# Tensor-engine scheduling around the second layer's router: when token tile 0's logits are issued, and where filler matmuls run before the expert jobs

A Trainium2 kernel in raw Bass, reviewed for correctness before it was run.

## The reference

~~~python
import math
import jax, jax.numpy as jnp
from jax import lax
import numpy as np
D_MODEL = 1024
BATCH = 1
SEQ = 256
DEPTH = 2
CHUNK = 64
D_MIX = D_MODEL
D_LRU = D_MIX // 2
LRU_BLOCKS = 8
LRU_BLOCK = D_LRU // LRU_BLOCKS
CONV_WIDTH = 4
LRU_C = 8.0
D_ATTN = D_MIX - D_LRU
HEAD_DIM = 64
N_Q_HEADS = D_ATTN // HEAD_DIM
N_KV_HEADS = 2
Q_PER_KV = N_Q_HEADS // N_KV_HEADS
D_KV = N_KV_HEADS * HEAD_DIM
WINDOW = 128
WINDOW_CHUNKS = WINDOW // CHUNK
BAND = WINDOW_CHUNKS * CHUNK
ROT_DIM = HEAD_DIM // 4
ROPE_THETA = 500000.0
MASK_VALUE = -1e30
OFF_GATE = D_LRU
OFF_Q = 2 * D_LRU
OFF_K = OFF_Q + D_ATTN
OFF_V = OFF_K + D_KV
D_IN = OFF_V + D_KV
D_FF = 2816
N_EXPERTS = 8
TOP_K = 2
D_FF_EXPERT = 2816
MOE_BLOCK = 256
N_DENSE = (DEPTH + 1) // 2
N_MOE = DEPTH // 2
DEEPNORM_ALPHA = (2 * DEPTH) ** 0.25
DEEPNORM_BETA = (8 * DEPTH) ** -0.25
LN_EPS = 1e-5
kernel_name = 'hybrid_rglru_swa_moe_deepnorm'
F32 = jnp.float32
def layer_norm(x, g, b):
    xf = x.astype(F32)
    mu = jnp.mean(xf, axis=-1, keepdims=True)
    var = jnp.mean(jnp.square(xf - mu), axis=-1, keepdims=True)
    return ((xf - mu) * lax.rsqrt(var + LN_EPS) * g.astype(F32) + b.astype(F32)).astype(x.dtype)
def causal_depthwise_conv(u, w, b):
    y = lax.conv_general_dilated(u, w[:, None, :].astype(u.dtype), window_strides=(1,),
                                 padding=[(CONV_WIDTH - 1, 0)],
                                 dimension_numbers=('NWC', 'WIO', 'NWC'),
                                 feature_group_count=u.shape[-1])
    return y + b.astype(u.dtype)
def rg_lru(u, wa, ba, wx, bx, lam):
    B, S, _ = u.shape
    uf = u.astype(F32)
    ub = uf.reshape(B, S, LRU_BLOCKS, LRU_BLOCK)
    r = jax.nn.sigmoid(jnp.einsum('bshi,hij->bshj', ub, wa.astype(F32)).reshape(B, S, D_LRU) + ba.astype(F32))
    i = jax.nn.sigmoid(jnp.einsum('bshi,hij->bshj', ub, wx.astype(F32)).reshape(B, S, D_LRU) + bx.astype(F32))
    log_a = -LRU_C * r * jax.nn.softplus(-lam.astype(F32))
    a = jnp.exp(log_a)
    b = jnp.sqrt(-jnp.expm1(2.0 * log_a)) * (i * uf)
    def combine(c1, c2):
        a1, b1 = c1
        a2, b2 = c2
        return a1 * a2, a2 * b1 + b2
    _, h = lax.associative_scan(combine, (a, b), axis=1)
    return h.astype(u.dtype)
def rope_partial(t, cos, sin):
    half = ROT_DIM // 2
    c = cos[None, :, None, :].astype(t.dtype)
    s = sin[None, :, None, :].astype(t.dtype)
    t1 = t[..., :half]
    t2 = t[..., half:ROT_DIM]
    return jnp.concatenate([t1 * c - t2 * s, t2 * c + t1 * s, t[..., ROT_DIM:]], axis=-1)
def chunk_window_attention(q, k, v, sink):
    B, S = q.shape[:2]
    nc = S // CHUNK
    qc = q.reshape(B, nc, CHUNK, N_KV_HEADS, Q_PER_KV, HEAD_DIM)
    def band(t):
        t = t.reshape(B, nc, CHUNK, N_KV_HEADS, HEAD_DIM)
        tp = jnp.pad(t, ((0, 0), (WINDOW_CHUNKS - 1, 0), (0, 0), (0, 0), (0, 0)))
        return jnp.concatenate([tp[:, j:j + nc] for j in range(WINDOW_CHUNKS)], axis=2)
    kb = band(k)
    vb = band(v)
    scores = jnp.einsum('bcqgrd,bckgd->bcgrqk', qc, kb).astype(F32) * (1.0 / math.sqrt(HEAD_DIM))
    key_chunk = (jnp.arange(nc)[:, None] - (WINDOW_CHUNKS - 1)
                 + (jnp.arange(BAND) // CHUNK)[None, :])
    valid = (key_chunk >= 0)[None, :, None, None, None, :]
    scores = jnp.where(valid, scores, MASK_VALUE)
    sk = sink.astype(F32).reshape(1, 1, N_KV_HEADS, Q_PER_KV, 1, 1)
    m = jnp.maximum(jnp.max(scores, axis=-1, keepdims=True), sk)
    p = jnp.exp(scores - m)
    p = p / (jnp.sum(p, axis=-1, keepdims=True) + jnp.exp(sk - m))
    out = jnp.einsum('bcgrqk,bckgd->bcqgrd', p.astype(v.dtype), vb)
    return out.reshape(B, S, N_Q_HEADS * HEAD_DIM)
def hybrid_mixer(x, w_in, conv_w, conv_b, wa, ba, wx, bx, lam, sink, w_out, cos, sin):
    B, S, _ = x.shape
    proj = x @ w_in
    u = proj[..., :OFF_GATE]
    gate = proj[..., OFF_GATE:OFF_Q]
    q = proj[..., OFF_Q:OFF_K].reshape(B, S, N_Q_HEADS, HEAD_DIM)
    k = proj[..., OFF_K:OFF_V].reshape(B, S, N_KV_HEADS, HEAD_DIM)
    v = proj[..., OFF_V:].reshape(B, S, N_KV_HEADS, HEAD_DIM)
    y_lru = jax.nn.gelu(gate) * rg_lru(causal_depthwise_conv(u, conv_w, conv_b), wa, ba, wx, bx, lam)
    y_attn = chunk_window_attention(rope_partial(q, cos, sin), rope_partial(k, cos, sin), v, sink)
    return jnp.concatenate([y_lru, y_attn], axis=-1) @ w_out
def swiglu(x, wg, wu, wd):
    return (jax.nn.silu(x @ wg) * (x @ wu)) @ wd
def moe_swiglu(x, router_w, router_b, wg, wu, wd):
    B, S, D = x.shape
    n_tok = B * S
    n_assign = n_tok * TOP_K
    n_blocks = n_assign // MOE_BLOCK + N_EXPERTS
    n_rows = n_blocks * MOE_BLOCK
    xt = x.reshape(n_tok, D)
    logits = xt.astype(F32) @ router_w.astype(F32) + router_b.astype(F32)
    top_logit, top_idx = lax.top_k(logits, TOP_K)
    top_w = jax.nn.softmax(top_logit, axis=-1)
    e_flat = top_idx.reshape(-1)
    tok_flat = jnp.arange(n_assign, dtype=jnp.int32) // TOP_K
    w_flat = top_w.reshape(-1)
    order = jnp.argsort(e_flat)
    e_sorted = e_flat[order]
    tok_sorted = tok_flat[order]
    w_sorted = w_flat[order]
    counts = jnp.sum(jax.nn.one_hot(e_flat, N_EXPERTS, dtype=jnp.int32), axis=0)
    starts = jnp.cumsum(counts) - counts
    padded = (counts + MOE_BLOCK - 1) // MOE_BLOCK * MOE_BLOCK
    pstarts = jnp.cumsum(padded) - padded
    pends = pstarts + padded
    dest = pstarts[e_sorted] + jnp.arange(n_assign, dtype=jnp.int32) - starts[e_sorted]
    row_tok = jnp.zeros((n_rows,), jnp.int32).at[dest].set(tok_sorted)
    row_w = jnp.zeros((n_rows,), F32).at[dest].set(w_sorted)
    block_start = jnp.arange(n_blocks, dtype=jnp.int32) * MOE_BLOCK
    block_e = jnp.minimum(jnp.sum(block_start[:, None] >= pends[None, :], axis=1), N_EXPERTS - 1)
    def expert_block(args):
        tok, w, e = args
        xb = xt[tok]
        h = jax.nn.silu(xb @ wg[e]) * (xb @ wu[e])
        return (h @ wd[e]).astype(F32) * w[:, None]
    y = lax.map(expert_block, (row_tok.reshape(n_blocks, MOE_BLOCK),
                               row_w.reshape(n_blocks, MOE_BLOCK), block_e))
    out = jnp.zeros((n_tok, D), F32).at[row_tok].add(y.reshape(n_rows, D))
    return out.astype(x.dtype).reshape(B, S, D)
def setup_inputs(seed: int = 0) -> dict:
    key = jax.random.key(seed)
    ks = jax.random.split(key, 24)
    def nrm(k, shape, scale):
        return jax.random.normal(k, shape, F32) * scale
    x = nrm(ks[0], (BATCH, SEQ, D_MODEL), 1.0)
    ln1_g = 1.0 + nrm(ks[1], (DEPTH, D_MODEL), 0.02)
    ln1_b = nrm(ks[2], (DEPTH, D_MODEL), 0.02)
    w_in = nrm(ks[3], (DEPTH, D_MODEL, D_IN), D_MODEL ** -0.5)
    w_in = w_in.at[..., OFF_V:].multiply(DEEPNORM_BETA)
    conv_w = nrm(ks[4], (DEPTH, CONV_WIDTH, D_LRU), CONV_WIDTH ** -0.5)
    conv_b = nrm(ks[5], (DEPTH, D_LRU), 0.02)
    lru_wa = nrm(ks[6], (DEPTH, LRU_BLOCKS, LRU_BLOCK, LRU_BLOCK), LRU_BLOCK ** -0.5)
    lru_ba = nrm(ks[7], (DEPTH, D_LRU), 0.02)
    lru_wx = nrm(ks[8], (DEPTH, LRU_BLOCKS, LRU_BLOCK, LRU_BLOCK), LRU_BLOCK ** -0.5)
    lru_bx = nrm(ks[9], (DEPTH, D_LRU), 0.02)
    a_c = jax.random.uniform(ks[10], (DEPTH, D_LRU), F32, 0.9, 0.999)
    sig = a_c ** (1.0 / LRU_C)
    lru_lambda = jnp.log(sig) - jnp.log1p(-sig)
    attn_sink = nrm(ks[11], (DEPTH, N_Q_HEADS), 0.5)
    w_out = nrm(ks[12], (DEPTH, D_MIX, D_MODEL), D_MIX ** -0.5 * DEEPNORM_BETA)
    ln2_g = 1.0 + nrm(ks[13], (DEPTH, D_MODEL), 0.02)
    ln2_b = nrm(ks[14], (DEPTH, D_MODEL), 0.02)
    ffn_w_gate = nrm(ks[15], (N_DENSE, D_MODEL, D_FF), D_MODEL ** -0.5)
    ffn_w_up = nrm(ks[16], (N_DENSE, D_MODEL, D_FF), D_MODEL ** -0.5)
    ffn_w_down = nrm(ks[17], (N_DENSE, D_FF, D_MODEL), D_FF ** -0.5 * DEEPNORM_BETA)
    router_w = nrm(ks[18], (N_MOE, D_MODEL, N_EXPERTS), D_MODEL ** -0.5)
    router_b = nrm(ks[19], (N_MOE, N_EXPERTS), 0.01)
    exp_w_gate = nrm(ks[20], (N_MOE, N_EXPERTS, D_MODEL, D_FF_EXPERT), D_MODEL ** -0.5)
    exp_w_up = nrm(ks[21], (N_MOE, N_EXPERTS, D_MODEL, D_FF_EXPERT), D_MODEL ** -0.5)
    exp_w_down = nrm(ks[22], (N_MOE, N_EXPERTS, D_FF_EXPERT, D_MODEL), D_FF_EXPERT ** -0.5 * DEEPNORM_BETA)
    return {'x': x, 'ln1_g': ln1_g, 'ln1_b': ln1_b, 'w_in': w_in, 'conv_w': conv_w, 'conv_b': conv_b,
            'lru_wa': lru_wa, 'lru_ba': lru_ba, 'lru_wx': lru_wx, 'lru_bx': lru_bx, 'lru_lambda': lru_lambda,
            'attn_sink': attn_sink, 'w_out': w_out, 'ln2_g': ln2_g, 'ln2_b': ln2_b,
            'ffn_w_gate': ffn_w_gate, 'ffn_w_up': ffn_w_up, 'ffn_w_down': ffn_w_down,
            'router_w': router_w, 'router_b': router_b,
            'exp_w_gate': exp_w_gate, 'exp_w_up': exp_w_up, 'exp_w_down': exp_w_down}
def reference(x, ln1_g, ln1_b, w_in, conv_w, conv_b, lru_wa, lru_ba, lru_wx, lru_bx, lru_lambda,
              attn_sink, w_out, ln2_g, ln2_b, ffn_w_gate, ffn_w_up, ffn_w_down,
              router_w, router_b, exp_w_gate, exp_w_up, exp_w_down):
    S = x.shape[1]
    pos = jnp.arange(S, dtype=F32)
    inv_freq = ROPE_THETA ** (-jnp.arange(0, ROT_DIM, 2, dtype=F32) / ROT_DIM)
    ang = pos[:, None] * inv_freq[None, :]
    cos = jnp.cos(ang)
    sin = jnp.sin(ang)
    for l in range(DEPTH):
        mix = hybrid_mixer(x, w_in[l], conv_w[l], conv_b[l], lru_wa[l], lru_ba[l], lru_wx[l], lru_bx[l],
                           lru_lambda[l], attn_sink[l], w_out[l], cos, sin)
        x = layer_norm(DEEPNORM_ALPHA * x + mix, ln1_g[l], ln1_b[l])
        if l % 2 == 0:
            j = l // 2
            ffn = swiglu(x, ffn_w_gate[j], ffn_w_up[j], ffn_w_down[j])
        else:
            j = l // 2
            ffn = moe_swiglu(x, router_w[j], router_b[j], exp_w_gate[j], exp_w_up[j], exp_w_down[j])
        x = layer_norm(DEEPNORM_ALPHA * x + ffn, ln2_g[l], ln2_b[l])
    return x
_drawn_inputs = setup_inputs
def setup_inputs(seed=0):
    import zlib
    import numpy as np
    out = dict(_drawn_inputs(seed))
    spreads = {}
    factors = {'lru_ba': 34.864, 'lru_bx': 39.525, 'attn_sink': 29.456, 'router_b': 8.0}
    for name, (base, spread) in spreads.items():
        noise = np.random.default_rng([zlib.crc32(name.encode()), seed]).standard_normal(out[name].shape)
        drawn = base * np.exp(spread * noise) if base else spread * noise
        out[name] = __import__('jax').numpy.asarray(drawn.astype(out[name].dtype))
    for name, factor in factors.items():
        out[name] = (out[name] * factor).astype(out[name].dtype)
    return out
~~~

## The kernel before

This version passed the check below.

Parts that the change does not touch are left out, as marked.

~~~python
from contextlib import ExitStack
import numpy as np
import concourse.bass as bass
from concourse import mybir
F32 = mybir.dt.float32
F32R = mybir.dt.float32r
I32 = mybir.dt.int32
U32 = mybir.dt.uint32
ALU = mybir.AluOpType
ACT = mybir.ActivationFunctionType
AX = mybir.AxisListType.X
P = 128
T = 256
NT = T // P
D = 1024
KT = D // P
DEPTH = 2
DLRU = 512
CT = DLRU // P
TAPS = 4
HD = 64
NH = 8
NKV = 2
CH = 64
ROT = 16
F = 2816
FC = 256
NCH = F // FC
NE = 8
ALPHA = float((2 * DEPTH) ** 0.25)
EPS = 1e-5
BIG = 1.0e6
PW = 2048
RING = 11
FREE = 5
RAW = RING + FREE
SLOTS = RAW + 1
SEQ = [*range(RING, RAW), *range(RING), RAW]
SPLIT = 3
HW = PW // 2
MIXP = 11
FFP = 3 * NCH
STREAM = 2 * MIXP + FFP
NPIECE = STREAM + NE * FFP
FFORDER = [("A", 0), ("B", 0)]
for _c in range(1, NCH):
    FFORDER += [("A", _c), ("B", _c), ("D", _c - 1)]
FFORDER += [("D", NCH - 1)]
STEP = {kc: i for i, kc in enumerate(FFORDER)}
H_AT = {STEP[("B", c)] + 1: c for c in range(NCH)}
T_AFTER = {(STEP[("A", 1)] if c == 0 else STEP[("D", c - 1)]): c for c in range(NCH - 1)}
HT_AT = {i + 1: c for i, c in T_AFTER.items()}
T_MID = STEP[("D", NCH - 2)]
SCAT_AFTER = {3: 0, 9: 1}
ACC_AT = {4: (0, 0), 7: (0, 1), 10: (1, 0), 13: (1, 1)}
ST_AFTER = 10
ST_AT = 11
S_AT = 14
GATHER_AFTER = {17: 0, 20: 1}
XG_AT = FFP - 1
XR_AT = 18
XG_WIDE_AT = 23
WIDE = 128
NARROW = 64
CLASSES = "WNWNWNWN"
NJ = len(CLASSES)
EVENT = {0: 0, 1: 1, 3: 2, 4: 3, 5: 4}
PAIR = {0: (1, 3), 4: (5, 7)}
MADE_IN = {J: made for made, two in PAIR.items() for J in two}
GAIN_AT = {3: (0, 0), 6: (0, 1), 9: (1, 0), 12: (1, 1)}
XH_AT = {7: 0, 13: 1}
ACC0_AT = {16: 0, 19: 1}
def pairs_before(event):
    return event - 3 if not isinstance(event, int) or event >= len(EVENT) else sum(EVENT[J] < event for J in PAIR)
EXTRA = 8
LAST_SPARE = max(range(RAW, NJ * FFP, SLOTS)) - (NJ - 1) * FFP
assert LAST_SPARE >= 0
FIRST = NE - 1
FIRST_S_AT = 22
FIRST_XR_AT = 26
FIRST_GATHER_AFTER = {25: 0, 28: 1}
NTAB = NJ + EXTRA + 1
def piece_of(m):
    J, i = divmod(m, FFP)
    return CLASSES[J], J // 2, i
def home(J, i):
    if isinstance(J, int):
        r, at = divmod(J * FFP + i, SLOTS)
        s = SEQ[at]
        return s, 16 * (r + 1 + (STREAM // RING if s < RING else 0))
    s = i % RING
    loads = len(range(SEQ.index(s), NJ * FFP, SLOTS))
    return s, J * (16 * FFP // RING) + 16 * (STREAM // RING + loads - NJ * FFP // RING + i // RING + 1)
def place(p):
    if p < STREAM:
        return p % RING, 16 * (p // RING + 1)
    return home(0, p - STREAM)
WARM = {"start": 8, "x1": 5, "mixer": 0, "dense": 0, "slots": 1}
POOL_PIECES = (MIXP + 1, MIXP + FFP + 1)
RTW = 3 * P + KT * NE + NE + 2 * KT
CHANW = TAPS * CT + 4 * CT
PARW = CHANW + 2 * NH
class Steps:
    def __init__(self, eng, sem):
        self.eng, self.sem, self.base, self.k = eng, sem, 0, 0
    def link(self, ins):
        self.mark(ins)
        self.settle()
    def mark(self, ins):
        self.k += 1
        ins.then_inc(self.sem, 1)
    def settle(self):
        self.eng.wait_ge(self.sem, self.base + self.k)
def build(nc, W, x_d, par_d, wbd_d, gb_d, cst_d, rt_d, out_d):
    with ExitStack() as ctx:
        def sb(name, shape, dt=F32):
            return ctx.enter_context(nc.sbuf_tensor(name, shape, dt))
        def sem(name):
            return ctx.enter_context(nc.semaphore(name))
        raw, low = [], []
        for s in range(RAW):
            with nc.sbuf_tensor(f"raw{s}", [P, PW], F32) as raw_piece:
                raw.append(raw_piece)
            low.append(sb(f"low{s}", [P, PW], F32R))
        whi = sb("whi", [P, SPLIT, PW], F32R)
        with nc.sbuf_tensor("x", [P, NT, D], F32) as x:
            pass
        xl = sb("xl", [P, NT, D], F32R)
        with nc.sbuf_tensor("ah", [P, KT * T], F32R) as ah:
            pass
        xgh = sb("xgh", [P, KT, P], F32R)
        xg = sb("xg", [P, KT, 2 * NARROW])
        with nc.sbuf_tensor("al", [P, KT * T], F32R) as al:
            pass
        xgl = sb("xgl", [P, KT, P], F32R)
        hT = sb("hT", [P, 2, P])
        al_rest = sb("al_rest", [P, 768])
        hth = sb("hth", [P, NT, FC], F32R)
        htl = sb("htl", [P, NT, FC], F32R)
        ident = sb("ident", [P, P])
        par = sb("par", [P, DEPTH, PARW])
        cs = sb("cs", [P, NT, 2, ROT])
        nsp = sb("nsp", [P, 5, DEPTH, CT])
        sm = sb("sm", [P, 5, 16])
        bnst = sb("bnst", [P, NT, 2, 6])
        mv = sb("mv", [P, NT, 2])
        rstd = sb("rstd", [P, NT])
        eps = sb("eps", [P, 1])
        extra_i = sb("extra_i", [P, 1], I32)
        jobs_i = sb("jobs_i", [P, NTAB], I32)
        junk = sb("junk", [P, 11])
        with nc.sbuf_tensor("scr", [P, 10384], F32) as scr:
            pass
        rtab = sb("rtab", [P, RTW])
        msc = sb("msc", [P, 256])
        S = sb("S", [P, NT, P], F32R)
        ST = sb("ST", [P, NT, P], F32R)
        he = sb("he", [P, FC])
        with nc.sbuf_tensor("yl", [P, D], F32R) as yl:
            pass
        xr = sb("xr", [P, D])
        with nc.sbuf_tensor("xT", [P, KT, T], F32) as xT:
            pass
        xh = sb("xh", [P, NT, D], F32R)
        tabs = sb("tabs", [P, 688])
        yh = sb("yh", [P, D], F32R)
        acc = sb("acc", [P, NT, D])
        with nc.sbuf_tensor("spare", [P, PW], F32) as spare:
            pass
        low_spare = sb("low_spare", [P, PW], F32R)
        gbx = spare[:, :].rearrange("p (a n) -> p a n", a=2)
        xTh = ah[:, :].rearrange("p (k t) -> p k t", k=KT)
        xTl = al[:, :].rearrange("p (k t) -> p k t", k=KT)
        def region(first, n, pat=None, **kw):
            r = scr[:, first:first + n]
            return r.rearrange(pat, **kw) if pat else r
        wbd = region(0, 1024, pat="p (g c n) -> p g c n", g=2, c=CT)
        avec = region(0, 1024, pat="p (c t) -> p c t", c=CT)
        up = region(1024, 1040, pat="p (c t) -> p c t", c=CT)
        tmp = region(1024, 1024, pat="p (c t) -> p c t", c=CT)
        uc = region(2064, 1024, pat="p (c t) -> p c t", c=CT)
        ri = region(3088, 2048, pat="p (g c t) -> p g c t", g=2, c=CT)
        pt = region(3088, 2048, pat="p (b r q) -> p b r q", b=4, r=4)
        gel = region(5136, 1024, pat="p (c t) -> p c t", c=CT)
        qkv = region(6160, 1536, pat="p (t n) -> p t n", t=NT)
        kd = region(7696, 512, pat="p (t g n) -> p t g n", t=NT, g=NKV)
        pr = region(6160, 2048, pat="p (b r k) -> p b r k", b=4, r=4)
        gb = region(6160, 2048, pat="p (a n) -> p a n", a=2)
        qT = region(8208, 1024, pat="p (r t) -> p r t", r=4)
        ropa = region(8208, 320, pat="p (t h n) -> p t h n", t=NT, h=10)
        ropb = region(8528, 320, pat="p (t h n) -> p t h n", t=NT, h=10)
        kT = region(9232, 640, pat="p (g t) -> p g t", g=NKV)
        vo = region(9872, 256, pat="p (t n) -> p t n", t=NT)
# ... lines 194 to 238 left out
        bank = ctx.enter_context(nc.psum_tensor("bank", [P, 8, 512], F32))
# ... lines 240 to 360 left out
        SB = (0, 1, 7, 6)
        LB = (6, 7, 0, 1)
# ... lines 363 to 421 left out
        def _(pool):
# ... lines 423 to 431 left out
            def job_tables():
# ... lines 433 to 435 left out
                G = nc.gpsimd
# ... lines 437 to 530 left out
        def _(pe):
# ... lines 532 to 549 left out
            quiet = htl[:, :, :].rearrange("p t n -> p (t n)")
            def keep_warm(n, b, src=ah[:, 4 * T:4 * T + 512]):
                for _ in range(n):
                    nc.tensor.matmul(bank[:, b, :], src[:, 0:P], src, start=True, stop=True)
            def split_ready(ph, t, g):
                pe.wait_ge(xTl_rdy, 4 * ph + 2 * t + g + 1)
            def three(out, sh, sl, mh, ml, first, last):
                nc.tensor.matmul(out, sh, mh, start=first, stop=False, skip_group_check=True)
                nc.tensor.matmul(out, sh, ml, start=False, stop=False, skip_group_check=True)
                return nc.tensor.matmul(out, sl, mh, start=False, stop=last, skip_group_check=True)
            def mixer(l):
                p0 = l * (MIXP + FFP)
                def wslot(p):
# ... lines 563 to 602 left out
                if l == 0:
                    pe.wait_ge(warm_rdy, 1)
                    keep_warm(WARM["start"], 6, quiet)
                else:
                    keep_warm(WARM["dense"], 6)
                if l == 0:
                    transpose_x(0, 0)
                    keep_warm(WARM["x1"], 5, quiet)
                    queries(0, 0, range(2))
                    transpose_x(0, 1)
# ... lines 613 to 647 left out
                channels(p0 + 6, 6)
                pe.wait_ge(qT_sb, 3 * (l + 1))
                for t in range(NT):
                    if t:
                        pe.wait_ge(gelu_rdy, 2 * (l + 1))
                    q = 2 * t
                    for r in range(4):
                        g = r // 2
                        for s in range(2):
                            d = slice(s * HD, (s + 1) * HD)
                            nc.tensor.matmul(bank[0:64, SB[2 * t + s], r * P:r * P + 64],
                                             qT[d, r, q * CH:(q + 1) * CH], kT[d, g, (q + 1) * CH:(q + 2) * CH],
                                             start=True, stop=True)
                        for s in range(2):
                            d = slice(s * HD, (s + 1) * HD)
                            last = nc.tensor.matmul(bank[64:128, SB[2 * t + s], r * P:(r + 1) * P],
                                                    qT[d, r, (q + 1) * CH:(q + 2) * CH],
                                                    kT[d, g, (q + 1) * CH:(q + 3) * CH], start=True, stop=True)
                            if r == 3 and t == 0:
                                last.then_inc(s_ps, 1)
                        if t:
                            for s in range(2):
                                d = slice(s * HD, (s + 1) * HD)
                                last = nc.tensor.matmul(bank[0:64, SB[2 * t + s], r * P + 64:(r + 1) * P],
                                                        qT[d, r, q * CH:(q + 1) * CH], kT[d, g, q * CH:(q + 1) * CH],
                                                        start=True, stop=True)
                                if r == 3:
                                    last.then_inc(s_ps, 1)
                pe.wait_ge(gelu_rdy, 2 * l + 1)
                pe.wait_ge(yl_rdy, 4 * l + 1)
                for t in range(NT):
                    down(p0 + 7, heads(0), True, False, t)
                def second(k, t, ns=(0, 1)):
                    piece(p0 + 8, k)
                    last = downmm((p0 + 8) % SPLIT, low_of(p0 + 8), k, heads(1)(t, k), False, False, t, ns)
                    if t == NT - 1 and 1 in ns:
                        last.then_inc(used, 1)
                def turn_p(b):
                    pe.wait_ge(p_rdy, 4 * l + b + 1)
                    for r in range(4):
                        last = nc.tensor.transpose(bank[:, SB[b], r * P:(r + 1) * P], pr[:, b, r, :], ident[:])
                    last.then_inc(pt_ps, 1)
                pe.wait_ge(yl_rdy, 4 * l + 2)
                second(0, 0)
                second(0, 1)
                second(1, 0)
                turn_p(0)
                turn_p(1)
                second(1, 1, (0,))
                turn_p(2)
                turn_p(3)
                for g in range(NKV):
                    for t in range(NT):
                        if g == 0:
                            pe.wait_ge(pt2_sb if t else pt_sb, 2 * l + 2)
                        for half, v in ((0, ve), (1, vo)):
                            for s in range(2):
                                dst = bank[s * HD:(s + 1) * HD, g, :].rearrange("p (r t) -> p r t", r=2)
                                c0 = t * P + half * CH
                                last = nc.tensor.matmul(dst[:, :, c0:c0 + CH], v[:, t, g * HD:(g + 1) * HD],
                                                        pt[:, 2 * t + s, 2 * g:2 * g + 2, half * CH:(half + 1) * CH],
                                                        start=True, stop=True)
                    last.then_inc(o_ps, 1)
                second(1, 1, (1,))
                for t in range(NT):
                    pe.wait_ge(res_rdy, 4 * l + 2 * t + 2)
                    for j in range(2, 4):
                        pe.wait_ge(yl_rdy, 4 * l + j + 1)
                        if j == 3 and l == DEPTH - 1:
                            if t:
                                transpose_x(2 * DEPTH - 1, 0)
                            down_last(p0 + 10, heads(j), t, 2 * l)
                        else:
                            down(p0 + 7 + j, heads(j), False, j == 3, t)
            def down(p, act_t, first, last_piece, t):
                for k in range(2):
                    piece(p, k)
                    last = downmm(p % SPLIT, low_of(p), k, act_t(t, k), first and k == 0, last_piece and k == 1, t)
                    if t == NT - 1:
                        last.then_inc(used, 1)
                if last_piece and t == 0:
                    last.then_inc(y_ps, 1)
            def down_last(p, act_t, t, ph):
                order = [(0, 0), (0, 1), (1, 0), (1, 1)] if t or ph == 1 else [(0, 0), (1, 0), (0, 1), (1, 1)]
                for n, k in order:
                    if n == 0:
                        piece(p, k)
                    last = downmm(p % SPLIT, low_of(p), k, act_t(t, k), False, k == 1, t, (n,))
                    if t == NT - 1 and n == 1:
                        last.then_inc(used, 1)
                    elif k == 1:
                        last.then_inc(y_ps, 1)
                    if t == NT - 1 and ph == 1 and (n, k) in ((0, 1), (1, 0)):
                        transpose_x(ph + 1, 0, (n,))
                    elif t == NT - 1 and (n, k) == (0, 1):
                        logits(0, (0,))
                        column_sums()
                    elif t == NT - 1 and (n, k) == (1, 0):
                        transpose_x(ph + 1, 1, (0,))
            def downmm(slot, wlow, k, parts, st, en, t, ns=(0, 1)):
                sh, sl = parts
                wh = whi[:, slot, k * HW:(k + 1) * HW]
                wl = wlow[:, k * HW:(k + 1) * HW]
                for n in ns:
                    nc.tensor.matmul(bank[:, 2 + 2 * t + n, :], sh, wh[:, n * 512:(n + 1) * 512], start=st, stop=False,
                                     skip_group_check=True)
                for n in ns:
                    nc.tensor.matmul(bank[:, 2 + 2 * t + n, :], sh, wl[:, n * 512:(n + 1) * 512], start=False,
                                     stop=False, skip_group_check=True)
                for n in ns:
                    last = nc.tensor.matmul(bank[:, 2 + 2 * t + n, :], sl, wh[:, n * 512:(n + 1) * 512], start=False,
                                            stop=en, skip_group_check=True)
                return last
            def gate_up(slot, wlow, half, k, th, tl, t, b):
                wh = whi[:, slot, k * 512:(k + 1) * 512]
                wl = wlow[:, k * 512:(k + 1) * 512]
                kk = 4 * half + k
                return three(bank[:, b, :], th[:, kk, t * P:(t + 1) * P], tl[:, kk, t * P:(t + 1) * P],
                             wh, wl, kk == 0, kk == KT - 1)
            def first_products(i, slot, wlow):
                for k in range(4):
                    if k % 2 == 0:
                        pe.wait_ge(lo_rdy, 2 * (STREAM + i) + k // 2 + 1)
                    if i == 0:
                        pe.wait_ge(xg0_rdy, k + 1)
                    elif k == 0:
                        pe.wait_ge(xgh_rdy, 1)
                    nc.tensor.matmul(bank[:, 0, :], xgh[:, 4 * i + k, :], whi[:, slot, k * 512:(k + 1) * 512],
                                     start=i == 0 and k == 0, stop=False, skip_group_check=True)
                    nc.tensor.matmul(bank[:, 0, :], xgh[:, 4 * i + k, :], wlow[:, k * 512:(k + 1) * 512], start=False,
                                     stop=False, skip_group_check=True)
                pe.wait_ge(xgl_rdy, i + 1)
                for k in range(4):
                    last = nc.tensor.matmul(bank[:, 0, :], xgl[:, 4 * i + k, :], whi[:, slot, k * 512:(k + 1) * 512],
                                            start=False, stop=i == 1 and k == 3, skip_group_check=True)
                    if k % 2:
                        last.then_inc(used, 1)
            def transpose_h(src, nt):
                for t in range(nt):
                    for k in range(2):
                        last = nc.tensor.transpose(bank[:, 6 + t, k * P:(k + 1) * P], src(t, k), ident[:])
                last.then_inc(hT_ps, 1)
            def dense():
                def gate_up_tile(i, half, t):
                    for k in range(4):
                        if k % 2 == 0:
                            piece(MIXP + i, k // 2)
                        last = gate_up((MIXP + i) % SPLIT, low_of(MIXP + i), half, k, xTh, xTl, t, t)
                        if i == 1 and t == 0:
                            if k == 1:
                                transpose_x(1, 1)
                            if k == 3:
                                last.then_inc(gu0_ps, 1)
                        if i == STEP[("B", NCH - 1)] and t == 0 and k == 3:
                            last.then_inc(gu0_ps, 1)
                        if t == NT - 1 and k % 2:
                            last.then_inc(used, 1)
                def turn_h(c):
                    pe.wait_ge(h_rdy, NT * (c + 1))
                    if c:
                        pe.wait_ge(hTl_rdy, c)
                    transpose_h(lambda t, k: hs[:, t, k * P:(k + 1) * P], NT)
                keep_warm(WARM["mixer"], 6)
                for t in range(NT):
                    if t == 0:
                        transpose_x(1, t)
                    for half in range(2):
                        split_ready(1, t, half)
                        gate_up_tile(half, half, t)
                for i, (kind, c) in enumerate(FFORDER[:T_MID]):
                    if i < 2:
                        continue
                    for t in range(NT):
                        if kind == "D":
                            if t == 0:
                                pe.wait_ge(hTl_rdy, c + 1)
                                if c == 0:
                                    pe.wait_ge(seed_rdy, 2 * NT)
                            hh, hl = hbuf[c % 2]
                            down(MIXP + i, lambda t, k: (hh[:, t, k * P:(k + 1) * P], hl[:, t, k * P:(k + 1) * P]),
                                 False, False, t)
                        else:
                            if kind == "A":
                                pe.wait_ge(h_rdy, NT * (c - 1) + t + 1)
                            gate_up_tile(i, "AB".index(kind), t)
                    if i in T_AFTER:
                        turn_h(T_AFTER[i])
                def part(c):
                    hh, hl = hbuf[c % 2]
                    return lambda t, k: (hh[:, t, k * P:(k + 1) * P], hl[:, t, k * P:(k + 1) * P])
                def half(p, k, c, t):
# ... lines 839 to 860 left out
            def gather_first(t, b, ks=range(4)):
# ... lines 862 to 867 left out
                if t == NT - 1:
                    last.then_inc(xg0_ps, 1)
            def logits(t, groups):
                for g in groups:
                    pe.wait_ge(xTa_rdy, 2 * t + g + 1)
# ... lines 873 to 940 left out
                    if t == 0:
                        pe.wait_ge(yl_sb, J)
                        pe.wait_ge(st_sb, J)
                    else:
                        pe.wait_ge(acc_rdy, J * 4 - 2)
                    if wide_before:
                        scatter_wide(t, 0, 4)
                        scatter_wide(t, 1, 5)
                    else:
                        scatter_narrow(t)
                if i == ST_AFTER:
                    pe.wait_ge(S_rdy, J + 1)
                    for t in range(NT):
                        if wide:
                            last = nc.tensor.transpose(bank[:, 7, t * P:(t + 1) * P], S[:, t, :].bitcast(F32), ident[:])
                        else:
                            for n in range(2):
                                last = nc.tensor.matmul(bank[n * NARROW:(n + 1) * NARROW, 7, t * P:(t + 1) * P],
                                                        S[:, t, 0:NARROW].bitcast(F32), ident[:], start=True, stop=True)
                    last.then_inc(st_ps, 1)
                halves = FIRST_GATHER_AFTER if first else GATHER_AFTER
                if i in halves and isinstance(J, int) and J in EVENT:
                    if halves[i] == 0:
                        if not first:
                            pe.wait_ge(acc_rdy, J * 4)
                        pe.wait_ge(S_rdy, J + 2)
                        gather_rows()
                    else:
                        turn_rows(EVENT[J])
            def wide_job(J, n, first):
                def turn_h(c):
                    pe.wait_ge(h_rdy, NT * NCH + J * NCH + c + 1)
                    transpose_h(lambda t, k: he[:, k * P:(k + 1) * P], 1)
                for i, (kind, c) in enumerate(FFORDER):
                    slot = (STREAM + n * FFP + i) % SPLIT
                    wl = low_slot(home(J, i)[0])
                    if first and i < 2:
                        first_products(i, slot, wl)
                        if i == 0:
                            counts()
                        continue
                    for h in range(2):
                        pe.wait_ge(lo_rdy, 2 * (STREAM + n * FFP + i) + h + 1)
                        if kind == "D":
                            if h == 0:
                                if c == 0:
                                    if first:
                                        pe.wait_ge(cnt_rdy, 1)
                                    else:
                                        pe.wait_ge(yl_sb, J)
                                pe.wait_ge(hTl_rdy, NCH + n * NCH + c + 1)
                            last = downmm(slot, wl, h, (hth[:, c % 2, h * P:(h + 1) * P], htl[:, c % 2, h * P:(h + 1) * P]),
                                          c == 0 and h == 0, c == NCH - 1 and h == 1, 0)
                        else:
                            if c == 0 and h == 0:
                                pe.wait_ge(xgl_rdy, 2 * n + "AB".index(kind) + 1)
                            for k in (2 * h, 2 * h + 1):
                                last = gate_up(slot, wl, "AB".index(kind), k, xgh, xgl, 0, c % 2)
                        last.then_inc(used, 1)
                        if i == T_MID and h == 0:
                            turn_h(NCH - 1)
                    if i in T_AFTER:
                        turn_h(T_AFTER[i])
                    between(i, J, True, False, first)
            def narrow_job(J, n, wide_before, event, at):
                if not wide_before:
                    pe.wait_ge(acc_rdy, (J - 1) * 4)
                    pe.wait_ge(S_rdy, J + 1)
                    gather_rows()
                    turn_rows(event)
                def turn_h(c):
                    pe.wait_ge(h_rdy, J * NCH + (NT * NCH + c + 1))
                    for n in range(2):
                        last = nc.tensor.matmul(bank[n * NARROW:(n + 1) * NARROW, 6, 0:P],
                                                he[:, n * NARROW:(n + 1) * NARROW], ident[:], start=True, stop=True)
                    last.then_inc(hT_ps, 1)
                for i, (kind, c) in enumerate(FFORDER):
                    slot, there = home(J, i)
                    pe.wait_ge(raw_in[slot], there)
                    for h in range(2):
                        if kind == "D" and h == 0:
                            if c == 0:
                                pe.wait_ge(yl_sb, J)
                            pe.wait_ge(hT_sb, n * NCH + (c + 1))
                        if kind != "D" and c == 0 and h == 0:
                            pe.wait_ge(xg_sb, 2 * pairs_before(event) + 2)
                        last = narrow_piece(kind, c, slot, h, at)
                        if h:
                            last.then_inc(freed, 1)
                        if i == T_MID and h == 0:
                            turn_h(NCH - 1)
                    if i in T_AFTER:
                        turn_h(T_AFTER[i])
                    between(i, J, False, wide_before, False)
            def router():
                logits(0, (1,))
                transpose_x(2 * DEPTH - 1, 1, (1,))
                logits(1, (0, 1))
                nc.tensor.matmul(bank[:, 1, 0:NE], ones, mk[:, 0, :], start=True, stop=False, skip_group_check=True)
                pe.wait_ge(S0_rdy, 1)
                gather_first(0, 0)
                pe.wait_ge(mk_rdy, 1)
                nc.tensor.matmul(bank[:, 1, 0:NE], tri, mk[:, 1, :], start=False, stop=True,
                                 skip_group_check=True).then_inc(pos_ps, 1)
                gather_first(0, 1)
                keep_warm(WARM["slots"], 6)
                pe.wait_ge(S_rdy, 1)
                gather_first(1, 0)
                gather_first(1, 1)
            mixer(0)
            dense()
            mixer(1)
            router()
            for J in range(NJ):
                if J == NJ - 2:
                    extra = pe.value_load(extra_i[0:1, 0:1], min_val=0, max_val=EXTRA)
                if CLASSES[J] == "W":
                    wide_job(J, J // 2, J == 0)
                else:
                    narrow_job(J, J // 2, True, EVENT[MADE_IN[J]], NARROW * (J - MADE_IN[J] > 1))
            def spread(jobs):
                pe.wait_ge(st_sb, jobs)
                pe.wait_ge(y_tail, 1)
                for t in range(NT):
                    for n in range(2):
                        r = slice(n * NARROW, (n + 1) * NARROW)
                        nc.tensor.matmul(bank[:, LB[2 * t + n], :], ST[r, t, :].bitcast(F32), y32[r, :],
                                         start=True, stop=True).then_inc(sc_ps, 1)
            with pe.If(extra < 1):
                spread(NJ)
            with pe.Else():
                with pe.Fori(0, extra) as x_:
                    narrow_job(x_ + NJ, x_ + NJ // 2, False, x_ + len(EVENT), 0)
                spread(extra + NJ)
        @block.scalar
        def _(act):
            act.dma_start(ident[:], cst_d[:, 0:P]).then_inc(ident_in, 16)
            def hi_half(p, h):
                if p == 0 and h == 0:
                    act.wait_ge(first_half, 16)
                elif h == 0 or p == 0:
                    act.wait_ge(raw_in[place(p)[0]], place(p)[1])
                if p >= SPLIT:
                    act.wait_ge(used, 2 * (p - SPLIT) + h + 1)
                nc.scalar.activation(whi[:, p % SPLIT, h * HW:(h + 1) * HW], piece_slot(place(p)[0])[:, h * HW:(h + 1) * HW],
                                     ACT.Copy).then_inc(hi_rdy, 1)
            def hi(p):
                for h in range(2):
                    hi_half(p, h)
            def split_x(ph, t, groups=(0, 1)):
                for g in groups:
                    act.wait_ge(xT_ps, 4 * ph + 2 * t + g + 1)
                    nc.scalar.activation(xTh[:, 4 * g:4 * g + 4, t * P:(t + 1) * P],
                                         bank[:, xbank(t, g), :].rearrange("p (k t) -> p k t", k=4),
                                         ACT.Copy).then_inc(xTh_rdy, 1)
            def std(ph, then_hi):
                for t in range(NT):
                    act.wait_ge(var_rdy, NT * ph + t + 1)
                    if ph == 0:
                        act.wait_ge(eps_rdy, 1)
                    nc.scalar.activation(rstd[:, t:t + 1], mv[:, t, 1:2], ACT.Sqrt, bias=eps[:, 0:1]).then_inc(std_rdy, 1)
                    if t == 0 and then_hi:
                        hi_half(then_hi, 1)
                    if ph < 2:
                        split_x(ph + 1, t)
            def last_rows(p):
                def copy_y(t, n):
                    if t == NT - 1 and n:
                        act.wait_ge(used, 2 * STREAM)
                    else:
                        act.wait_ge(y_ps, 5 + 2 * t + n)
                    nc.scalar.activation(x[:, t, n * 512:(n + 1) * 512], bank[:, 2 + 2 * t + n, :],
                                         ACT.Copy).then_inc(yx_rdy, 1)
                def copy_xT(t, g):
                    act.wait_ge(xT_ps, 12 + 2 * t + g + 1)
                    nc.scalar.activation(xT[:, 4 * g:4 * g + 4, t * P:(t + 1) * P],
                                         bank[:, xbank(t, g), :].rearrange("p (k t) -> p k t", k=4),
                                         ACT.Copy).then_inc(xTa_rdy, 1)
                def root(t):
                    act.wait_ge(var_rdy, NT * 2 + t + 1)
                    nc.scalar.activation(rstd[:, t:t + 1], mv[:, t, 1:2], ACT.Sqrt, bias=eps[:, 0:1]).then_inc(std_rdy, 1)
                def centre(t, n):
                    act.wait_ge(nm_rdy, t + 1)
                    sl = x[:, t, n * 512:(n + 1) * 512]
                    nc.scalar.activation(sl, sl, ACT.Identity, bias=mv[:, t, 0:1],
                                         scale=rstd[:, t:t + 1]).then_inc(z_rdy, 1)
                copy_y(0, 0)
                copy_y(0, 1)
                hi_half(p, 0)
                root(0)
                copy_xT(0, 0)
# ... lines 1132 to 1141 left out
                centre(1, 1)
            def mixer(l):
                p0 = l * (MIXP + FFP)
                if l == 0:
# ... lines 1146 to 1237 left out
                else:
                    hi_half(p0 + 12, 0)
                    std(0, p0 + 12)
            def dense():
                def high_h(c):
                    act.wait_ge(hT_ps, c + 1)
# ... lines 1244 to 1282 left out
                std(1, MIXP + FFP + 1)
            mixer(0)
            dense()
            mixer(1)
            nc.scalar.activation(junk[:, 6:7], ident[:, 0:1], ACT.Exp)
            hi_half(STREAM + 2, 0)
# ... lines 1289 to 1435 left out
        def _(dve):
            chain = Steps(dve, dve_step)
            link = chain.link
            V = nc.vector
# ... lines 1440 to 1559 left out
            def softplus_series():
# ... lines 1561 to 1573 left out
                V.tensor_scalar(nsp[:, 0], q, -1.0, None, ALU.mult).then_inc(nsp_rdy, 1)
            def mixer(l):
                p0 = l * (MIXP + FFP)
                pl = par[:, l, :]
# ... lines 1578 to 1716 left out
                norm(2 * l, p0 + MIXP)
            def dense():
                def low_h(c):
                    dve.wait_ge(hTh_rdy, c + 1)
# ... lines 1721 to 1745 left out
                norm(1, MIXP + FFP)
            mixer(0)
            dense()
            mixer(1)
            V.tensor_tensor(tw[:, 0, :], mx8[:, :, 1], mx8[:, :, 0], ALU.subtract).then_inc(tw_in, 1)
            def tables():
# ... lines 1752 to 1795 left out
            def expert_split(n, i, h):
                J = 2 * n
# ... lines 1798 to 1892 left out
            LINKS = 2
# ... lines 1894 to 1932 left out
def pack_weights(v):
    W = np.empty((NPIECE, P, PW), np.float32)
# ... lines 1935 to 1968 left out
def kernel(**inputs):
# ... lines 1970 to 1972 left out
    W = pack_weights(v)
# ... lines 1974 to 2011 left out
    aps = [nc.dram_tensor(k, a.shape, F32, kind="ExternalInput").ap() for k, a in arrays.items()]
    out = nc.dram_tensor("out_d", (NT, P, D), F32, kind="ExternalOutput").ap()
# ... lines 2014 to 2017 left out
~~~

## The change

The change shortens the path from the last mixer's down projection to the routing decision. Both halves of token tile 0's router logits are now issued inside `down_last`, while tile 1's projection is still running, so the top-2 selection for tile 0 can begin sooner. The slot this frees at the start of `router()` is filled with dummy matmuls through `keep_warm`. The `slots` count rises to two so that the array keeps its faster clock while it waits for the last half row to be copied out and transposed.

~~~diff
--- before.py
+++ after.py
@@ -94,9 +94,9 @@
 def place(p):
     if p < STREAM:
         return p % RING, 16 * (p // RING + 1)
     return home(0, p - STREAM)
-WARM = {"start": 8, "x1": 5, "mixer": 0, "dense": 0, "slots": 1}
+WARM = {"start": 8, "x1": 5, "mixer": 0, "dense": 0, "slots": 2}
 POOL_PIECES = (MIXP + 1, MIXP + FFP + 1)
 RTW = 3 * P + KT * NE + NE + 2 * KT
 CHANW = TAPS * CT + 4 * CT
 PARW = CHANW + 2 * NH
@@ -739,9 +739,9 @@
                         last.then_inc(y_ps, 1)
                     if t == NT - 1 and ph == 1 and (n, k) in ((0, 1), (1, 0)):
                         transpose_x(ph + 1, 0, (n,))
                     elif t == NT - 1 and (n, k) == (0, 1):
-                        logits(0, (0,))
+                        logits(0, (0, 1))
                         column_sums()
                     elif t == NT - 1 and (n, k) == (1, 0):
                         transpose_x(ph + 1, 1, (0,))
             def downmm(slot, wlow, k, parts, st, en, t, ns=(0, 1)):
@@ -1032,9 +1032,9 @@
                     if i in T_AFTER:
                         turn_h(T_AFTER[i])
                     between(i, J, False, wide_before, False)
             def router():
-                logits(0, (1,))
+                keep_warm(WARM["slots"], 6)
                 transpose_x(2 * DEPTH - 1, 1, (1,))
                 logits(1, (0, 1))
                 nc.tensor.matmul(bank[:, 1, 0:NE], ones, mk[:, 0, :], start=True, stop=False, skip_group_check=True)
                 pe.wait_ge(S0_rdy, 1)
~~~

## The check

The check is the build for the chip, then a run in the instruction-level simulator with its race detector on. The run must end, and the outputs must be finite and agree with the reference within bounds. The ways it can end:

A. it passes
B. a data race: two accesses to the same memory (SBUF, PSUM or DRAM) that nothing orders, a PSUM bank conflict among them
C. a semaphore race: a wait that different increments can meet, or an increment or clear that is not ordered with a wait and can change what the wait sees
D. deadlock or hang: instructions wait on each other for ever, whether the build finds the cycle, the simulator stops, or the run times out
E. NaN or inf turns up in an output or on the way
F. wrong values: finite, but they differ from the reference by more than the check allows
G. a read of memory that was never written or still holds another tile's data, or an access out of bounds
H. the build refuses the kernel: no space, an operand or instruction that the hardware rules do not allow, or a check of the builder such as low-precision accumulation
I. the chip stops the program with an error

## The review, before the run

**Order on the tensor engine, last mixer, t = 1, ph = 2.** `order` is (0,0), (0,1), (1,0), (1,1).
- After (0,1): `logits(0, (0, 1))`, then `column_sums()`.
- After (1,0): `transpose_x(3, 1, (0,))`.
- After (1,1): `router()` begins with `keep_warm(2, 6)`, then `transpose_x(3, 1, (1,))`, then `logits(1, (0, 1))`.

**Bank 6, the least trusted place.** `keep_warm` writes all 512 columns of `bank[:, 6, :]` with `start=True` and waits on nothing.
- When the new call runs, the transpose of tile 1, group 0 has been issued. Its reader is ACT's `copy_xT(1, 0)`, which waits for `xT_ps` 12+2+0+1 = 15 and increments `xTa_rdy` to 3.
- The tensor engine first waits for `xTa_rdy` 3 in `logits(1, ...)`, after the filler. The newest such wait before the filler is 2, from tile 0.
- So if `xbank(1, 0)` is 6, the filler overwrites the transposed rows, and its write is unordered against ACT's read.

**Which bank is `xbank(1, 0)`?** The definition is not shown.
- Banks 2 to 5 hold the projection sums (`2 + 2 * t + n`).
- Bank 0 is excluded for t = 1. In `dense`, `transpose_x(1, 1)` runs in the middle of the open gate/up group in bank 0.
- That leaves 1, 6 and 7, and 6 + g is the natural choice.
- After `transpose_x(0, 0)` the start-up code warms with bank 5 instead of 6.
- The old order fits reuse by group: `logits(0, (0,))` waits for `xTa_rdy` 1 before tile 1's group 0 is transposed, and `logits(0, (1,))` waits for 2 before group 1.
- If group 0 sits in bank 7 instead, the new call is harmless, because tile 0's group 1 was already awaited.

The old `keep_warm(..., 6)` later in `router()` is safe. It follows `logits(1, (0, 1))`, which waits for `xTa_rdy` 4. The new call lacks that protection.

**`column_sums()` against the logits.** It used to precede the end of tile 0's logits, so a semaphore on the last logits matmul also covered the column sums. Now it follows them. If the vector engine relies on that increment, or reads tile 0's logits from the same bank, this is a second race. A separate semaphore would close it; that code is hidden.

**Deadlock.** `logits(0, (0, 1))` now waits for `xTa_rdy` 2 before (1,0) and (1,1).
- ACT's `copy_xT(0, 1)` must therefore come before `copy_y(1, 1)`, which waits for `used` at `2 * STREAM`, reached only after (1,1).
- `copy_y(1, 0)` may come first: it needs `y_ps` 7, and (0,1) gives that before the logits.
- The transposes of tile 0 are both issued before `down_last` at t = 1, so the copy is ready early. An ACT order that hangs is unlikely.

**Source operand of the filler.** `ah[:, 1024:1536]` overlays the first half of `xg`. It was written long before, and its later writers already had to follow the old filler. It does not overlap `xgh`. No uninitialised read and no new race appears there.

**Counts.** No semaphore increment is added or removed, and `keep_warm` increments nothing. `y_ps`, `used` and `xT_ps` totals are unchanged.

**Accumulation groups.** Tile 0's logits become contiguous, which is safer than before. The open groups in banks 4 and 5 are not touched by the filler.

**Numerics and build.** No operand shape or dtype is new. If the overwritten rows escaped the race detector, tile 1's routing would be wrong.

Chances: A 29%, B 56%, C 1%, D 6%, E 1%, F 5%, G 1%, H 1%, I 0%.

Forecast: B

## The result

The version failed with a data race.

~~~text
PsumBankConflict: PSUM bank conflict (core 0): Activation READ(bank) and the earlier PE WRITE(bank) both use PSUM bank 6, partitions 0-31, and nothing orders them: the earlier instruction is PE instruction #1872 and engine Activation is only synchronized with PE instructions through #1867. Two engines may not access one 2048-byte PSUM bank within the same 32-partition quadrant at the same time, reads included and whether or not their bytes overlap (here partitions 0-127 on PE and 0-127 on Activation): the bank is one single-ported RAM per partition and the hardware does not arbitrate. On trn2 the NEFF runs to completion and NRT reports TRAINIUM_NC_ERROR_TYPE_PSUM_COLLISION (NRT_EXEC_COMPLETED_WITH_ERR, code 1004), a colliding read can return corrupted data and a colliding Activation or DVE write is mostly dropped; measured for every pairing of a PE write, an Activation read or write and a DVE read or write in one block, clean across quadrants and across banks. Order the two with a semaphore wait, or put them on different banks. (neuron-cc's scheduler fences such pairs, in a pass concourse does not run; Tile serializes the accesses to each PSUM bank.)
Prior Instruction I-4904 :  PE Matmult out=[dt.float32@bank_set+3072:[[4096, 128], [1, 512]]] in=[dt.float32r@ah_set+1024:[[2048, 128], [1, 512]], dt.float32r@ah_set+1024:[[2048, 128], [1, 128]]] start_tensor_calc=True stop_tensor_calc=True tile_size=(128, 128) tile_position=(0, 0) 
Current Instruction I-9440 : ACT Activation wait:S[xT_ps]>=15 out=[dt.float32@xT_set+128:[[2048, 128], [256, 4], [1, 128]]] in=[dt.float32@bank_set+3072:[[4096, 128], [1, 512]], 0, 1, 0] func=ActivationFunctionType.Copy  update:S[xTa_rdy]++1
~~~

## The repair

A later version passed the same check. Against the failing version:

~~~diff
--- before.py
+++ after.py
@@ -1027,19 +1027,19 @@
                         last = narrow_piece(kind, c, slot, h, at)
                         if h:
                             last.then_inc(freed, 1)
                         if i == T_MID and h == 0:
                             turn_h(NCH - 1)
                     if i in T_AFTER:
                         turn_h(T_AFTER[i])
                     between(i, J, False, wide_before, False)
             def router():
-                keep_warm(WARM["slots"], 6)
+                keep_warm(WARM["slots"], 2)
                 transpose_x(2 * DEPTH - 1, 1, (1,))
                 logits(1, (0, 1))
                 nc.tensor.matmul(bank[:, 1, 0:NE], ones, mk[:, 0, :], start=True, stop=False, skip_group_check=True)
                 pe.wait_ge(S0_rdy, 1)
                 gather_first(0, 0)
                 pe.wait_ge(mk_rdy, 1)
                 nc.tensor.matmul(bank[:, 1, 0:NE], tri, mk[:, 1, :], start=False, stop=True,
                                  skip_group_check=True).then_inc(pos_ps, 1)
                 gather_first(0, 1)
~~~

## Why

**The fault.** The new line `keep_warm(WARM["slots"], 6)` at the top of `router()` lets the tensor engine write PSUM bank 6 while that bank still holds transposed rows that ScalarE has not copied out.

**Both parties can be read off the message.**
- The prior instruction writes `bank_set+3072`. 3072 / 512 = 6, so this is bank 6, columns 0 to 511. Its operands start at `ah_set+1024` with widths 512 and 128, which is `src=ah[:, 4 * T:4 * T + 512]` and `src[:, 0:P]`. It is a `keep_warm` matmul.
- The current instruction waits for `S[xT_ps]>=15` and writes `xT_set+128`. In `copy_xT(t, g)` the wait is 12 + 2t + g + 1, which is 15 for t = 1, g = 0, and column offset 128 is t = 1. It reads `bank_set+3072`, so `xbank(1, 0)` is 6.

**Order on the tensor engine, last mixer, t = 1.**
1. Products (0,1), then `logits(0, (0, 1))`, whose newest printed wait is `pe.wait_ge(xTa_rdy, 2 * t + g + 1)` = 2, then `column_sums()`, whose body is not shown.
2. Products (1,0), then `transpose_x(ph + 1, 1, (0,))` into bank 6. This raises `xT_ps` to 15.
3. Products (1,1), with no wait in the printed code because `piece` is called only for n = 0.
4. The filler into bank 6.

The copy's wait ties ScalarE to the engine only as far as the transposes of step 2. In the printed code, the first wait that tells the engine the copy is done is the one for `xTa_rdy` 3 in `logits(1, (0, 1))`, after the filler.

The instruction numbers fit. Step 3 is three matmuls and the filler two. If the last transpose is #1867 and only matmuls are numbered, the second filler is #1872.

In the older order no filler stood between that transpose and `logits(1, (0, 1))`. The older `keep_warm` into bank 6 sits later in `router()`, behind `xTa_rdy` 4.

**The repair.** Only the bank number changes, from 6 to 2. In this mixer bank 2 holds tile 0's first half sum (`2 + 2 * t + n`), which `copy_y(0, 0)` reads. On ScalarE `copy_y(0, 0)` stands before `copy_xT(0, 0)`, whose increment brings `xTa_rdy` to 1. The engine waits for 1 and 2 in `logits(0, (0, 1))` before the filler, so that reader has finished. The next use of bank 2 in the printed code is the first job's down product, which opens with `start=True`. This is a cure by ordering: the filler no longer destroys live data.

**What has nothing to do with it.** `logits(0, (0, 1))` inside `down_last` and `"slots": 2` both survive in the version that passes. By the code, a single filler into bank 6 would lack the same wait (not run).

**What stays open.** The definition of `xbank` is not shown; the message fixes only its value for (1, 0). The message calls the filler the earlier instruction. It does not show what values the copy would have delivered.

## On a chip

Yes, if the two accesses meet in time: the Trainium skill's PSUM page states that a TensorE write and a ScalarE read on one bank and quadrant at the same time raise a collision with status 1004 and mostly return wrong data. Even without an overlap in time, the code lets the filler replace tile 1's transposed rows before the copy, which would feed the router wrong logits. This rests on that page and the code; no chip run is shown.

## The review in hindsight

The forecast was B, and the cause named is the one the tool reported: the same filler call, the same ScalarE copy and the same bank.

The step that decided it was comparing the wait that protects the bank with the place of the new writer: "The tensor engine first waits for `xTa_rdy` 3 in `logits(1, ...)`, after the filler." The unseen `xbank(1, 0)` was narrowed by elimination from printed code: the projection sums in banks 2 to 5 and the open gate/up group in bank 0. The tool confirmed 6. The contrast with the older `keep_warm` call behind `xTa_rdy` 4 was also correct.

The suspicion about `column_sums()` moving behind the logits did not come true. The repaired version keeps that order and passes. The review had tied it to hidden code and not counted it as settled. The deadlock suspicion is closed by the same run.

## What to carry to other kernels

A dummy matmul is a full writer of its PSUM bank. When filler is added or moved, list the last access to that bank on every other engine, and find the wait on the tensor engine, ahead of the filler, that proves this access has finished. A wait that covers a call later in the same function does not protect a call placed before it. If no such wait exists at that point, look for a bank whose last access an earlier wait already covers, and check also that it holds no open accumulation group or data still to be read, and that its next group opens with `start=True`.
